# A change to a kernel

A Trainium2 kernel in raw Bass. Each change is traced through the code before it is run; then its result is given, and at the end why.

## The inputs

From the reference program:

~~~python
D_MODEL = 1024
BATCH = 1
SEQ = 256
DEPTH = 2
DEC_BATCH = 8
DEC_SEQ = 1
PAST_LEN = 2048
PAGE_SIZE = 128
POOL_WIDTH = D_MODEL // 2
POOL_WINDOWS = (2, 4, 8, 16)
N_POOL_GROUPS = len(POOL_WINDOWS)
POOL_GROUP = POOL_WIDTH // N_POOL_GROUPS
POOL_STATE = max(POOL_WINDOWS) - 1
SSM_WIDTH = D_MODEL // 2
SSM_GROUP = 16
N_SSM_GROUPS = SSM_WIDTH // SSM_GROUP
SSM_STATE = 64
DT_MIN = 1e-3
DT_MAX = 1e-1
IN_WIDTH = POOL_WIDTH + SSM_WIDTH + 2 * D_MODEL
D_FF = 11 * D_MODEL // 4
N_EXPERTS = 8
TOP_K = 2
D_FF_EXPERT = 7 * D_MODEL // 2
N_DENSE = (DEPTH + 1) // 2
N_MOE = DEPTH // 2
ALPHA = (2.0 * DEPTH) ** 0.25
BETA = (8.0 * DEPTH) ** -0.25
LN_EPS = 1e-5
kernel_name = "hybrid_pool_s5_deepnorm_moe_step"
~~~

The reference program's inputs, by name, type and shape:

~~~text
x_prompt: float32 [1, 256, 1024]
x_sample: float32 [8, 1, 1024]
state_pool: float32 [2, 8, 15, 512]
state_ssm_re: float32 [2, 8, 32, 64]
state_ssm_im: float32 [2, 8, 32, 64]
ln1_g: float32 [2, 1024]
ln1_b: float32 [2, 1024]
w_in: float32 [2, 1024, 3072]
b_in: float32 [2, 3072]
w_pool: float32 [2, 4, 128, 128]
pool_scale: float32 [2, 512]
lambda_re: float32 [2, 32, 64]
lambda_im: float32 [2, 32, 64]
log_dt: float32 [2, 32]
b_re: float32 [2, 32, 64, 16]
b_im: float32 [2, 32, 64, 16]
c_re: float32 [2, 32, 16, 64]
c_im: float32 [2, 32, 16, 64]
d_skip: float32 [2, 32, 16]
w_glu: float32 [2, 512, 512]
b_glu: float32 [2, 512]
w_proj_a: float32 [2, 512, 1024]
w_proj_b: float32 [2, 512, 1024]
w_out: float32 [2, 1024, 1024]
ln2_g: float32 [2, 1024]
ln2_b: float32 [2, 1024]
w_ffn_gate: float32 [1, 1024, 2816]
w_ffn_up: float32 [1, 1024, 2816]
w_ffn_down: float32 [1, 2816, 1024]
w_router: float32 [1, 1024, 8]
b_router: float32 [1, 8]
w_moe_gate: float32 [1, 8, 1024, 3584]
w_moe_up: float32 [1, 8, 1024, 3584]
w_moe_down: float32 [1, 8, 3584, 1024]
~~~

## The kernel

This version passes the check below. Parts that the changes do not touch are left out, as marked.

~~~python
import math
from contextlib import ExitStack
import concourse.bass as bass
from concourse import mybir
F32 = mybir.dt.float32
F32R = mybir.dt.float32r
I32 = mybir.dt.int32
ALU = mybir.AluOpType
ACT = mybir.ActivationFunctionType
AX = mybir.AxisListType
P = 128
D = 1024
KD = D // P
SEQ = 256
NDEC = 8
T = SEQ + NDEC
TILES = ((0, P), (P, P), (2 * P, NDEC))
DEPTH = 2
CHUNK = 8
NCH = SEQ // CHUNK
UC = NCH + NDEC
# ... lines 22 to 26 left out
NG = 32
# ... lines 28 to 32 left out
NFT = FF // P
NE = 8
FE = 7 * D // 2
FCH = 512
NFC = FE // FCH
ALPHA = (2.0 * DEPTH) ** 0.25
# ... lines 39 to 45 left out
NBANK = 8
MAXPASS = 3 * NE
# ... lines 48 to 54 left out
        for key, at in [(("ub", l), PW), (("ua", l), 0)] + [(("gate", l, n), PW + SW + 512 * n) for n in range(4)]:
# ... lines 56 to 75 left out
for _f in range(NFC + 1):
# ... lines 77 to 81 left out
def psum_plan():
    tiles = [(("x", k), "ad"[k % 2]) for k in range(KD)]
# ... lines 84 to 86 left out
    for l in range(DEPTH):
# ... lines 88 to 98 left out
        tiles += [(("pa", l, m), "d") for m in range(KD)]
        tiles += [(("y", l, i), "ad"[i % 2]) for i in range(NG // 4)]
        tiles += [(("yt", l, k), "a") for k in range(4)] + [(("ytd", l), "a"), (("state", l), "a"), (("stated", l), "a")]
        tiles += [(("glu", l, m), "a") for m in range(4)]
        tiles += [(("pb", l, m), "d") for m in range(KD)] + [(("out", l, m), "d") for m in range(KD)]
        tiles += [(("mean", l, 0), "d"), (("var", l, 0), "d")]
        if l == 0:
            for f in range(NFT):
                tiles += [(("fg", f), "a"), (("fu", f), "d")]
                if f == 3:
                    tiles += [(("ct", 1, r), "d") for r in range(2)]
# ... lines 110 to 116 stand in the diff
        self.keys = [k for k, _ in tiles]
        self.filled = {k: i + 1 for i, (k, _) in enumerate(tiles)}
        count = {"a": 0, "d": 0}
        self.emptied = {}
        for k, owner in tiles:
            count[owner] += 1
# ... lines 123 to 143 stand in the diff
            return ctx.enter_context(nc.sbuf_tensor(name, shape, dt))
        def sem(name):
            return ctx.enter_context(nc.semaphore(name))
# ... lines 147 to 153 stand in the diff
        colD = sb("colD", [P, 8])
        dskT = sb("dskT", [GC, DEPTH * NG])
        tiny = sb("tiny", [P, 20, DEPTH * NQ])
        powv = sb("powv", [P, 2, NQ, CHUNK])
        scr = sb("scr", [P, 2, NQ * NCH // 2])
        ident = sb("ident", [P, P])
        tri = sb("tri", [P, P])
        ones = sb("ones", [P, P])
        avg = sb("avg", [P, P])
        iota = sb("iota", [P, P])
        pmask = sb("pmask", [NDEC * PSTATE, 4, NDEC])
# ... lines 165 to 173 left out
        npass_i = sb("npass_i", [1, 1], I32)
# ... lines 175 to 177 left out
        with ExitStack() as early:
            def sb_early(name, shape):
                return early.enter_context(nc.sbuf_tensor(name, shape, F32))
# ... lines 181 to 195 left out
        xg_hi = sb("xg_hi", [P, KD, P], F32R)
        xg_lo = sb("xg_lo", [P, KD, P], F32R)
# ... lines 198 to 203 left out
        hT = wide_t[:, 0:NFT, :]
# ... lines 205 to 219 left out
        def block3(a, x, y, z=None):
            if z is None:
                return part(a, "p (x y) -> p x y", x=x, of=(x, y))
            return part(a, "p (x y z) -> p x y z", x=x, y=y, of=(x, y, z))
        toep = block3(0, NG, P)
        w1T = [block3(4096 + 2048 * r, NQ, P) for r in range(2)]
        vmat = [block3(8192 + 2304 * r, NQ, NPOW, GC) for r in range(2)]
        w1n = [block3(WORK + 2048 * r, NQ, CHUNK, GC) for r in range(2)]
        kern = block3(WORK, NG, P)
        utok = block3(WORK, NG, CHUNK, GC)
        ytok = block3(WORK, CHUNK, NG, GC)
        ucol = block3(WORK + 4096, NG, UC)
        sprev = [block3(WORK + 4096 + NG * UC + NQ * UC * r, NQ, UC) for r in range(2)]
        turned = [r_all[:, 4 * T + 512 * r:4 * T + 512 * r + 512].rearrange("p (q c) -> p q c", q=NQ) for r in range(2)]
        mixed = [wide[:, 20 * T + 512 * r:20 * T + 512 * r + 512].rearrange("p (q c) -> p q c", q=NQ) for r in range(2)]
# ... lines 235 to 258 stand in the diff
        dsk = r_all[0:DEPTH * NG, 3 * P:3 * P + GC]
        iota_i = r_all[:, 4 * P:5 * P].bitcast(I32)
        rows = [spool[0:PSTATE, :], rows_d[:, :]]
        bank = [ctx.enter_context(nc.psum_tensor(f"bank{i}", [P, 512], F32)) for i in range(NBANK)]
        landed = [sem(f"weights_landed{i}") for i in range(RING)]
        used = sem("weights_used")
        filled = sem("tiles_filled")
        emptied = {"a": sem("tiles_emptied_by_act"), "d": sem("tiles_emptied_by_dve")}
        x_in, prm_in, cols_in, layer_in, router_in, lnb_in, stored = map(
            sem, ("x_in", "params_in", "columns_in", "layer_in", "router_in", "lnb_in", "stored"))
        pool_step, dve_step = sem("gpsimd_step"), sem("dve_step")
        const_ready, prm_rows, prm_ready = sem("constants_ready"), sem("prm_rows_ready"), sem("params_transposed")
        exp_arg, exp_ready, trig_arg, trig_ready = map(sem, ("exp_arg", "exp_ready", "trig_arg", "trig_ready"))
        vmat_ready, w1n_ready = sem("vmat_ready"), sem("w1n_ready")
        kern_ready, toep_zero, toep_ready, utok_zero = map(sem, ("kern_ready", "toep_zero", "toep_ready", "utok_zero"))
        udec_ready = sem("udec_ready")
        gelu_arg, gelu_tanh, y_ready, ob_ready, m_ready = map(
            sem, ("gelu_arg", "gelu_tanh", "y_ready", "ob_ready", "merged_ready"))
        centred, squared, std_ready, norm_ready, x_next = map(
            sem, ("centred", "squared", "std_ready", "norm_ready", "x_next"))
        rows_out, states_out = sem("rows_out"), sem("states_out")
        sel_ready, rexp_arg, rexp_ready, npass_ready = map(
# ... lines 281 to 287 stand in the diff
            return bank[tiles.bank[key]]
        def wait_emptied(eng, key):
# ... lines 290 to 296 stand in the diff
            eng.wait_ge(emptied[owner],
                        i * per_pass.count[owner] + (tiles.count[owner] + n - back * per_pass.count[owner]))
        def landed_slot(eng, s, i):
            at = n_plan + s
            eng.wait_ge(landed[at % RING], i * (16 * PER_PASS // RING) + 16 * (at // RING + 1))
# ... lines 302 to 304 left out
        def load_columns(eng, which, signal):
            for at, name, n in which:
                src = w[name].rearrange("l n -> (l n)").rearrange("(r n) -> r n", n=P)[0:n, :]
                eng.dma_start(cols[at:at + n, :], src).then_inc(signal, 16)
        LAYER_DMAS = 10
        def all_passes(eng):
            eng.wait_ge(npass_ready, 1)
            return eng.Fori(0, eng.value_load(npass_i[0:1, 0:1], min_val=NE, max_val=MAXPASS))
        block = ctx.enter_context(nc.Block())
        @block.sync
        def _(sp):
# ... lines 316 to 345 left out
            sp.wait_ge(npass_ready, 1)
            npass = sp.value_load(npass_i[0:1, 0:1], min_val=NE, max_val=MAXPASS)
# ... lines 348 to 352 left out
        def _(pool):
            n_step = 0
            def step(ins):
                nonlocal n_step
                n_step += 1
                ins.then_inc(pool_step, 1)
                pool.wait_ge(pool_step, n_step)
            def ready(ins):
# ... lines 361 to 373 left out
            pool.memset(utok[NCH:UC, :, :, :], 0.0).then_inc(utok_zero, 1)
# ... lines 375 to 395 left out
            for l in range(DEPTH):
                pool.dma_start(pool_s[l, :, 0:PSTATE - 1, :].rearrange("b r n -> b (r n)"),
                               w["state_pool"][l, :, 1:PSTATE, :].rearrange("b r n -> b (r n)")).then_inc(stored, 16)
                if l == 1:
                    toeplitz(l)
                    pool.wait_ge(toep_ready, 16 * CHUNK * 2)
                    pool.memset(utok[NCH:UC, :, :, :], 0.0).then_inc(utok_zero, 1)
# ... lines 403 to 408 left out
                for r, (one, dec) in enumerate(((re_p, re_s), (im_p, im_s))):
                    pool.dma_start(one[l].rearrange("a g p -> (a g p)").rearrange("(q n) -> q n", n=P),
                                   srow_p[:, r, :]).then_inc(states_out, 16)
                    pool.dma_start(dec[l].rearrange("b g p -> (b g p)").rearrange("(q n) -> q n", n=P),
# ... lines 413 to 418 stand in the diff
                pool.wait_ge(y_out, h + 1)
                if m == P:
                    for jl in range(4):
                        pool.dma_start(y_prompt[0].rearrange("(c j) n -> j c n", j=CHUNK)[4 * h + jl],
                                       acc[32 * jl:32 * jl + 32, h, :]).then_inc(stored, 16)
                        n_stored += 1
                else:
                    pool.dma_start(y_sample.rearrange("b o n -> (b o) n"), acc[0:m, h, :]).then_inc(stored, 16)
# ... lines 427 to 431 left out
        def _(act):
# ... lines 433 to 450 left out
            for k in range(0, KD, 2):
                act.activation(xT[:, k, :], tile_in(act, ("x", k))[:, 0:T], ACT.Copy).then_inc(emptied["a"], 1)
# ... lines 453 to 459 left out
            act.activation(tiny[:, 7, :], tiny[:, 5, :], ACT.Sin, bias=consts[:, 1:2], scale=-1.0).then_inc(trig_ready, 1)
            def transposed_w1(l):
                for r in range(2):
                    for i in range(4):
                        act.activation(w1T[r][:, 4 * i:4 * i + 4, :],
                                       tile_in(act, ("w1t", l, r, i))[:, :].rearrange("p (q n) -> p q n", q=4),
                                       ACT.Copy).then_inc(emptied["a"], 1)
            def mixer(l):
                act.wait_ge(prm_ready, 3)
                for m in range(4):
                    ps = tile_in(act, ("ua", l, m))
                    bias = colT[:, C_BIN + 24 * l + m:C_BIN + 24 * l + m + 1]
                    act.activation(udec[:, m, :], ps[:, SEQ:T], ACT.Identity, bias=bias).then_inc(udec_ready, 1)
# ... lines 473 to 475 left out
                for i in range(3):
                    a, b = 12 * i, min(12 * i + 12, NG)
                    act.activation(ucol[:, a:b, :],
                                   tile_in(act, ("ut", l, i))[:, 0:(b - a) * UC].rearrange("p (g c) -> p g c", c=UC),
                                   ACT.Copy).then_inc(emptied["a"], 1)
# ... lines 481 to 483 left out
                for r in range(2):
                    act.activation(sprev[r][:, :, NCH:UC],
                                   tile_in(act, ("h0", l, r))[:, 0:P].rearrange("p (b q) -> p q b", q=NQ),
                                   ACT.Copy).then_inc(emptied["a"], 1)
                for s in range(2):
                    n = (PSTATE, NDEC)[s]
                    act.activation(rows[s], tile_in(act, ("rows", l, s))[0:n, :], ACT.Copy).then_inc(emptied["a"], 1)
                if l == 0:
                    transposed_w1(l)
                for g in range(4):
                    act.activation(oaT[:, g, :], tile_in(act, ("mix", l, g))[:, 0:T], ACT.Copy,
                                   scale=colD[:, 4 * l + g:4 * l + g + 1]).then_inc(emptied["a"], 1)
                for i in range(0, NG // 4, 2):
                    to = ytok.rearrange("p j (q h) c -> p h j q c", h=2)[0:UC, 0, :, 2 * i:2 * i + 4, :]
                    act.activation(to,
                                   tile_in(act, ("y", l, i))[0:UC, :].rearrange("p (g j c) -> p j g c", g=4, j=CHUNK),
                                   ACT.Copy).then_inc(emptied["a"], 1)
                for k in range(4):
                    ps = tile_in(act, ("yt", l, k))
                    act.activation(yT[:, k, 0:SEQ], ps[:, 0:SEQ], ACT.Copy, scale=0.5)
                    act.activation(gel[:, k, 0:SEQ], ps[:, 0:SEQ], ACT.Square, scale=math.sqrt(0.044715)).then_inc(emptied["a"], 1)
                ps = tile_in(act, ("ytd", l))[:, 0:4 * NDEC].rearrange("p (k b) -> p k b", k=4)
                act.activation(yT[:, :, SEQ:T], ps, ACT.Copy, scale=0.5)
                act.activation(gel[:, :, SEQ:T], ps, ACT.Square, scale=math.sqrt(0.044715)).then_inc(emptied["a"], 1)
                if l == 1:
                    act.wait_ge(states_out, 16 * 4)
                act.activation(srow_p[:, :, :], tile_in(act, ("state", l))[0:NQ, 0:2 * P]
                               .rearrange("p (r n) -> p r n", r=2), ACT.Copy).then_inc(emptied["a"], 1)
                act.activation(srow[:, :, :], tile_in(act, ("stated", l))[:, 0:2 * P]
                               .rearrange("p (r n) -> p r n", r=2), ACT.Copy).then_inc(emptied["a"], 1)
# ... lines 514 to 536 left out
            def dense_ffn():
                act.wait_ge(rows_out, 16 * 2)
                load_layer(1)
                for f in range(NFT):
                    if f >= 2:
                        wait_emptied(act, ("fu", f - 2))
                    act.activation(silu_f[:, f % 2, :], tile_in(act, ("fg", f))[:, 0:T], ACT.Silu)\
                        .then_inc(emptied["a"], 1)
                transposed_w1(1)
            mixer(0)
            layer_norm(0, 0)
            dense_ffn()
# ... lines 549 to 570 stand in the diff
                    act.wait_ge(used, i * PER_PASS + (n_plan + s - PAIRS + 1))
                    act.activation(w_hi[s % PAIRS][:, :], ring_slot[:, :], ACT.Copy).then_inc(w_hi_ready, 1)
                def hidden_hi(f):
                    g = (f - 2) % NFC
                    act.wait_ge(used, i * PER_PASS + (n_plan + PASS_SLOTS.index(("down", g, 1)) + 1
                                                      - (PER_PASS if f < 2 else 0)))
                    act.activation(hidT_hi[f % 2][:, :, :], pass_tile_in(act, ("hT", f), i)[:, :]
# ... lines 578 to 583 stand in the diff
                    if (what, h) == ("gate", 1):
# ... lines 585 to 602 stand in the diff
        def _(dve):
            n_step = 0
            def step(ins):
                nonlocal n_step
                n_step += 1
                ins.then_inc(dve_step, 1)
                dve.wait_ge(dve_step, n_step)
            def tt(out, a, b, op):
                return dve.tensor_tensor(out, a, b, op)
# ... lines 612 to 642 left out
            for k in range(1, KD, 2):
                dve.tensor_copy(xT[:, k, :], tile_in(dve, ("x", k))[:, 0:T]).then_inc(emptied["d"], 1)
# ... lines 645 to 739 left out
            def s5_outputs(l):
                c_wait = tiles.emptied[("ct", l, 1)][1]
# ... lines 742 to 747 left out
            def kernel_rows(l):
# ... lines 749 to 756 left out
                wait_emptied(dve, ("kern", l, NG // 4 - 1))
                tt(kern[0:GC, :, 0:GC], kern[0:GC, :, 0:GC], skip, ALU.add).then_inc(kern_ready, 1)
            def pooling(l):
# ... lines 760 to 774 left out
                for g, wd in enumerate(WINDOWS):
# ... lines 776 to 782 left out
                    ins = dve.scalar_tensor_tensor(out=poolT[:, g, SEQ:T], in0=pdec[:, g, :], scalar=1.0 / wd,
# ... lines 784 to 897 left out
            def dense_ffn():
                for f in range(NFT):
                    wait_emptied(dve, ("fg", f))
                    tt(hT[:, f, :], silu_f[:, f % 2, :], tile_in(dve, ("fu", f))[:, 0:T], ALU.mult)\
# ... lines 902 to 907 left out
                        s5_outputs(1)
                    if f == 14:
                        s5_inputs(1)
                kernel_rows(1)
# ... lines 912 to 917 stand in the diff
                ins.then_inc(ready, 1)
            def routing():
                (LG, EQ, SC, BEST, SECOND, SEL, GATE, POS, WAY) = route
                (M1, M2, DIFF, EX, DEN, W1, W2, MX) = small3[0], small3[1], small3[2], small3[3], small3[4], small3[5], \
                    small3[6], small3[7]
                def over_e(v):
                    return v.unsqueeze(2).to_broadcast([P, 3, NE])
                dve.tensor_copy(logit_rows[0:NE, :], tile_in(dve, ("logit",))[0:NE, 0:T]).then_inc(emptied["d"], 1)
# ... lines 926 to 929 left out
                ps = tile_in(dve, ("logits",))
                tt(LG[:, 0:2, :], ps[:, 0:2 * NE].rearrange("p (h e) -> p h e", e=NE),
                   brt[:, :].unsqueeze(1).to_broadcast([P, 2, NE]), ALU.add)
                tt(LG[0:NDEC, 2, :], ps[0:NDEC, 2 * NE:3 * NE], brt[0:NDEC, :], ALU.add).then_inc(emptied["d"], 1)
                wait_emptied(dve, ("logits",))
                for m, one in ((M1, BEST), (M2, SECOND)):
# ... lines 936 to 938 left out
                    step(dve.tensor_reduce(MX, SC, AX.X, ALU.max))
                    step(tt(one, SC, over_e(MX), ALU.is_equal))
                    if one is BEST:
                        step(dve.scalar_tensor_tensor(out=LG, in0=BEST, scalar=-3.0e38, in1=LG, op0=ALU.mult, op1=ALU.add))
                tt(SEL, BEST, SECOND, ALU.add).then_inc(sel_ready, 1)
                tt(DIFF, M2, M1, ALU.subtract).then_inc(rexp_arg, 1)
                dve.memset(pos_of, -1.0)
                dve.memset(gate_of, 0.0)
                dve.memset(POS, 0.0)
                step(dve.memset(sel_of, 0.0))
# ... lines 949 to 954 stand in the diff
                dve.tensor_reduce(MX[:, 0:1], ps[:, 3 * NE:4 * NE], AX.X, ALU.max).then_inc(emptied["d"], 1)
                wait_emptied(dve, ("pos",))
                for c, at in enumerate(rounds):
                    ins = dve.tensor_scalar(pos_of[:, :, at], POS, float(-P * c), None, ALU.add)
                step(ins)
                slots(pick, sel_of, 0, pick_ready)
                step(dve.tensor_scalar(DEN[:, 0:1], MX[:, 0:1], float(P), float(NE), ALU.is_gt, ALU.mult))
                step(dve.tensor_scalar(DEN[:, 1:2], MX[:, 0:1], float(2 * P), float(NE), ALU.is_gt, ALU.mult))
                step(tt(DEN[:, 0:1], DEN[:, 0:1], DEN[:, 1:2], ALU.add))
                dve.tensor_scalar(npass_i[0:1, 0:1], DEN[0:1, 0:1], float(NE), None, ALU.add).then_inc(npass_ready, 1)
                dve.wait_ge(npass_ready, 1)
                dve.wait_ge(rexp_ready, 1)
                step(dve.tensor_scalar(DEN, EX, 1.0, None, ALU.add))
                step(dve.reciprocal(W1, DEN))
                step(tt(W2, EX, W1, ALU.mult))
                tt(BEST, BEST, over_e(W1), ALU.mult)
# ... lines 971 to 984 stand in the diff
                    m = TILES[h][1]
                    part_ = acc[0:m, h, 512 * half:512 * half + 512]
                    tt(part_, part_, pass_tile_in(dve, ("scatter", s), i)[0:m, :], ALU.add).then_inc(emptied["d"], 1)
            def one_pass(i):
                def hidden_lo(f):
                    dve.wait_ge(hidT_hi_ready, i * NFC + (f + 1))
                    tt(hidT_lo[f % 2][:, :, :], pass_tile_in(dve, ("hT", f), i)[:, :]
                       .rearrange("p (f s) -> p f s", f=4), hidT_hi[f % 2][:, :, :], ALU.subtract)\
                        .then_inc(emptied["d"], 1)
                for s in range(PER_PASS):
# ... lines 995 to 1005 stand in the diff
                    if (what, h) == ("gate", 1) and f > 0:
                        hidden_lo(f - 1)
                    if (what, h) == ("up", 1):
                        wait_pass_emptied(dve, ("g", f), i)
# ... lines 1010 to 1022 stand in the diff
                step(dve.memset(mv, 1.0))
                for h, (_, m) in enumerate(TILES):
                    for half in range(2):
                        ins = dve.bn_stats(stats[0:m, h, 6 * half:6 * half + 6], acc[0:m, h, 512 * half:512 * half + 512])
                    step(ins)
                    step(dve.bn_aggr(mv[0:m, h, :], stats[0:m, h, :]))
                dve.tensor_scalar(VAR, mv[:, :, 1], EPS, None, ALU.add).then_inc(fvar_ready, 1)
                dve.wait_ge(fstd_ready, 1)
                step(dve.reciprocal(Y, STD))
                rsqrt(Y, None, VAR, TMP)
                dve.wait_ge(lnb_in, 32)
                for h, (_, m) in enumerate(TILES):
                    row = acc[0:m, h, :]
                    step(dve.tensor_scalar(row, row, mv[0:m, h, 0:1], Y[0:m, h:h + 1], ALU.subtract, ALU.mult))
                    step(tt(row, row, lnb[0:m, 0, :], ALU.mult))
                    tt(row, row, lnb[0:m, 1, :], ALU.add).then_inc(y_out, 1)
            angles()
            s5_tables(0)
            mixer(0)
# ... lines 1042 to 1055 stand in the diff
            def mm(out, lhsT, rhs, start, stop, signal=None):
                ins = pe.matmul(out, lhsT, rhs, start=start, stop=stop, skip_group_check=True)
                if signal is not None:
                    ins.then_inc(signal, 1)
                elif owed[0]:
                    ins.then_inc(used, 1)
                    owed[0] = 0
                return ins
            def turn_over(out, in_, n, signal=None, at=0):
                ins = pe.transpose(out, in_, ident[at:at + n, at:at + n])
                if signal is not None:
# ... lines 1067 to 1070 left out
            def claim(key):
                i = tiles.filled[key] - 1
                if i >= NBANK:
                    wait_emptied(pe, tiles.keys[i - NBANK])
                return bank[tiles.bank[key]]
            def slot(key):
                i = slot_of[key]
                _, _, k, n = plan[i]
# ... lines 1079 to 1136 left out
            def mixer(l):
# ... lines 1138 to 1203 left out
                for i in range(NG // 4):
                    ps = claim(("y", l, i))
                    half = i % 2
# ... lines 1207 to 1214 left out
                wait_emptied(pe, ("y", l, NG // 4 - 2))
                wait_emptied(pe, ("y", l, NG // 4 - 1))
# ... lines 1217 to 1241 left out
            def keep_warm(key, n):
                wait_emptied(pe, key)
                for _ in range(n):
                    mm(bank[tiles.bank[key]][:, 0:P], ident[:, :], ident[:, :], True, True)
# ... lines 1246 to 1305 left out
            for i in range(6):
                h, half = i // 2, i % 2
                at, m = TILES[h]
                ps = claim(("xtok", i))
                for kk in range(4):
                    turn_over(ps[0:m, P * kk:P * kk + P], xT[:, 4 * half + kk, at:at + m], P, filled if kk == 3 else None)
            pe.wait_ge(sel_ready, 1)
            pe.wait_ge(const_ready, 11)
            ps = claim(("pos",))
            for h in range(4):
                m = TILES[h][1] if h < 3 else P
                for hh in range(min(h + 1, 3)):
                    mk = TILES[hh][1]
                    mat = tri if hh == h else ones
                    mm(ps[0:m, NE * h:NE * h + NE], mat[0:mk, 0:m], route[5][0:mk, hh, :], hh == 0, hh == min(h, 2),
                       filled if h == 3 and hh == 2 else None)
# ... lines 1322 to 1338 stand in the diff
                at = same.index(key)
                wait_pass_emptied(pe, same[at - 1], i, back=int(at == 0))
                return bank[b]
            def split_slot(what, f, h, i):
                s = PASS_SLOTS.index((what, f, h))
                pe.wait_ge(w_lo_ready, i * PER_PASS + (s + 1))
                k = 2 if what == "down" else 4
                return [v[s % PAIRS][:, :].rearrange("p (k n) -> p k n", k=k) for v in (w_hi, w_lo)]
            def mm_split(out, x, wt, start, stop, signal, ends_slot):
                mm(out, x[0], wt[0], start, False)
                mm(out, x[0], wt[1], False, False)
                mm(out, x[1], wt[0], False, stop, through(signal) if ends_slot else signal)
# ... lines 1351 to 1361 stand in the diff
                    ps = claim_in_pass((name, f), i)
                    for h in range(2):
                        wt = split_slot(what, f, h, i)
                        for kk in range(4):
                            k = 4 * h + kk
                            mm_split(ps[:, :], (xg_hi[:, k, :], xg_lo[:, k, :]), (wt[0][:, kk, :], wt[1][:, kk, :]),
                                     k == 0, k == KD - 1, filled if k == KD - 1 else None, kk == 3)
                def hidden_transposed(f):
                    wait_pass_emptied(pe, ("u", f), i)
                    ps = claim_in_pass(("hT", f), i)
                    for n in range(4):
                        turn_over(ps[:, P * n:P * n + P], hid_e[f % 2][:, P * n:P * n + P], P, filled if n == 3 else None)
                def down(f):
# ... lines 1375 to 1377 left out
                    wait_pass_emptied(pe, ("hT", f), i)
                    steps = [(h, kk, n) for h in range(2) for kk in range(2) for n in range(2)]
                    if f == NFC - 1:
                        steps = [(h, kk, n) for n in range(2) for h in range(2) for kk in range(2)]
                    wt = [None, None]
                    for h, kk, n in steps:
                        if wt[h] is None:
                            wt[h] = split_slot("down", f, h, i)
                        k = 2 * h + kk
                        end = f == NFC - 1 and k == 3
# ... lines 1388 to 1413 stand in the diff
            with pe.Fori(0, npass) as i:
                one_pass(i)
            scatter(npass)
_OUTS = [(1, SEQ, D), (NDEC, 1, D), (DEPTH, 1, PSTATE, PW), (DEPTH, 1, NG, NS), (DEPTH, 1, NG, NS),
         (DEPTH, NDEC, PSTATE, PW), (DEPTH, NDEC, NG, NS), (DEPTH, NDEC, NG, NS)]
def kernel(**inputs):
    import numpy as _np
    import concourse.bacc as _bacc
    from concourse.bass_utils import run_bass_kernel_spmd as _run
# ... lines 1423 to 1432 left out
~~~

## The check

Each version is built for the chip and then run in the instruction-level simulator with its race detector on. The run must end, and the outputs must be finite and agree with the reference within bounds. A version can fail by a data race, a semaphore race, a deadlock, NaN or inf, wrong values, a read of memory that it has not written, or a refusal by the build. The simulator fills memory that was never written with NaN and refuses most reads of bytes that still belong to an earlier tile.

## Change 1, to the kernel above

~~~diff
--- before.py
+++ after.py
@@ -110,7 +110,6 @@
             tiles += s5_matrices(1)
             tiles += [(("down", m), "d") for m in range(KD)] + [(("mean", l, 1), "d"), (("var", l, 1), "d")]
     tiles += [(("logit",), "d"), (("logits",), "d")] + [(("xtok", i), "a") for i in range(6)] + [(("pos",), "d")]
-    tiles += [(("gather0", 0), "d"), (("gather0", 1), "d")]
     return tiles
 class Tiles:
     def __init__(self, tiles):
@@ -123,21 +122,35 @@
             self.emptied[k] = (owner, count[owner])
         self.count = count
         self.bank = {k: i % NBANK for i, k in enumerate(self.keys)}
-PASS_TILES = [(("scatter", _s), "d", (7, 6, 4, 5)[_s % 4]) for _s in range(6)]
-for _f in range(NFC):
-    PASS_TILES += [(("g", _f), "a", 2 * (_f % 2)),
-                   (("hT", _f - 1), "d", 6 + (_f - 1) % 2) if _f > 0 else (("spread",), "a", 7),
+PASS_TILES = [(("g", 0), "a", 0)]
+PASS_TILES += [(("scatter", _s), "d", (7, 6, 4, 5, 2, 3)[_s]) for _s in range(6)]
+PASS_TILES += [(("u", 0), "d", 1), (("spread",), "d", 7)]
+for _f in range(1, NFC):
+    PASS_TILES += [(("g", _f), "a", 2 * (_f % 2)), (("hT", _f - 1), "d", 6 + (_f - 1) % 2),
                    (("u", _f), "d", 2 * (_f % 2) + 1)]
-PASS_TILES += [(("hT", NFC - 1), "d", 6 + (NFC - 1) % 2), (("gather", 0), "d", 2), (("gather", 1), "d", 3)]
-PASS_TILES += [(("ye", 0), "a", 4), (("ye", 1), "d", 5)]
+PASS_TILES += [(("hT", NFC - 1), "d", 6 + (NFC - 1) % 2)]
+CARRIED = [(("gather", 0), "d", 2), (("gather", 1), "d", 3), (("ye", 0), "d", 4), (("ye", 1), "d", 5)]
+class PassTiles:
+    def __init__(self):
+        order = PASS_TILES + CARRIED
+        self.keys = [k for k, _, _ in order]
+        self.bank = {k: b for k, _, b in order}
+        self.filled = {k: i + 1 for i, k in enumerate(self.keys)}
+        self.count = {"a": 0, "d": len(CARRIED)}
+        self.emptied = {}
+        for k, owner, _ in PASS_TILES:
+            self.count[owner] += 1
+            self.emptied[k] = (owner, self.count[owner])
+        for i, (k, owner, _) in enumerate(CARRIED):
+            self.emptied[k] = (owner, self.count[owner] + i + 1)
 def trunk_kernel(nc, w, outs):
     y_prompt, y_sample, pool_p, re_p, im_p, pool_s, re_s, im_s = outs
     plan = weight_plan(w)
     n_plan = len(plan)
     slot_of = {key: i for i, (key, _, _, _) in enumerate(plan)}
     tiles = Tiles(psum_plan())
-    per_pass = Tiles([(k, owner) for k, owner, _ in PASS_TILES])
-    pass_bank = {k: b for k, _, b in PASS_TILES}
+    per_pass = PassTiles()
+    pass_bank = per_pass.bank
     assert PER_PASS % RING == 0
     with ExitStack() as ctx:
         def sb(name, shape, dt=F32):
@@ -147,7 +160,17 @@
         ring = [sb(f"weights{i}", [P, SLOT]) for i in range(RING)]
         WORK = 8 * 1024 + 2 * NQ * NPOW * GC
         prod_size = NQ * NPOW * GC
-        ssm = sb("ssm", [P, WORK + 4096 + 2 * NG * UC])
+        SSM = WORK + 4096 + 2 * NG * UC
+        with ExitStack() as shared:
+            ssm = shared.enter_context(nc.sbuf_tensor("ssm", [P, SSM], F32))
+        xtok_hi = sb("xtok_hi", [P, 3, D], F32R)
+        xtok_lo = sb("xtok_lo", [P, 3, D], F32R)
+        y_hi = sb("y_hi", [P, D], F32R)
+        y_lo = sb("y_lo", [P, D], F32R)
+        pick = sb("pick", [P, 3, P], F32R)
+        spread = sb("spread", [P, 3 * P], F32R)
+        ROUTER = 2 * 3 * D + 2 * D + 2 * 3 * P
+        sb("rest_of_ssm", [P, SSM - ROUTER])
         prmT = sb("prmT", [P, 96])
         colT = sb("colT", [P, C_END])
         colH = sb("colH", [P, C_END])
@@ -235,24 +258,22 @@
         gel = block3(WORK + 4096, 4, T)
         std4 = block3(WORK + 4096, 4, T)
         silu_f = block3(WORK + 4096 + 4 * T, 2, T)
-        xtok = block3(0, 3, D)
-        acc = block3(3072, 3, D)
-        silu_e = [ssm[:, 7168 + 512 * i:7680 + 512 * i] for i in range(2)]
-        hid_e = [ssm[:, 8192 + 512 * i:8704 + 512 * i] for i in range(2)]
-        y_e = ssm[:, 10240:11264]
-        pick = block3(11264, 3, P)
-        pickg = block3(11648, 3, P)
-        logit_rows = ssm[:, 16000:16000 + T]
-        spread = ssm[:, 12032:12032 + T]
+        acc = block3(8960, 3, D)
+        silu_e = [ssm[:, 12032 + 512 * i:12544 + 512 * i] for i in range(2)]
+        hid_e = [ssm[:, 13056 + 512 * i:13568 + 512 * i] for i in range(2)]
+        pickg = block3(14080, 3, P)
+        lnb = block3(14464, 2, D)
         NR = MAXPASS + 1
-        pos_of = block3(12800, 3, NR)
-        sel_of = block3(12900, 3, NR)
-        gate_of = block3(13000, 3, NR)
-        lnb = block3(13312, 2, D)
-        route = [block3(15400 + 24 * i, 3, NE) for i in range(9)]
-        small3 = [ssm[:, 15700 + 4 * i:15703 + 4 * i] for i in range(16)]
-        stats = block3(15800, 3, 12)
-        mv = block3(15840, 3, 2)
+        pos_of = block3(17960, 3, NR)
+        sel_of = block3(18040, 3, NR)
+        gate_of = block3(18120, 3, NR)
+        route = [block3(18200 + 24 * i, 3, NE) for i in range(9)]
+        small3 = [ssm[:, 18420 + 4 * i:18423 + 4 * i] for i in range(16)]
+        stats = block3(18500, 3, 12)
+        mv = block3(18540, 3, 2)
+        gslot = ssm[:, 18560:18561]
+        logit_rows = ssm[:, 18600:18600 + T]
+        assert 8960 == ROUTER
         prm = r_all[0:96, 0:P]
         dtrow = r_all[0:96, P:P + 2]
         cols = r_all[0:C_END, 2 * P:3 * P]
@@ -281,7 +302,10 @@
             sem, ("sel_ready", "router_exp_arg", "router_exp_ready", "npass_ready"))
         pick_ready, pickg_ready = sem("pick_ready"), sem("pickg_ready")
         w_hi_ready, w_lo_ready = sem("w_hi_ready"), sem("w_lo_ready")
-        xg_hi_ready, hidT_hi_ready, scatter_zero = map(sem, ("xg_hi_ready", "hidT_hi_ready", "scatter_zero"))
+        xg_hi_ready, hidT_hi_ready = map(sem, ("xg_hi_ready", "hidT_hi_ready"))
+        router_zero, gslot_zero = map(sem, ("router_tiles_zero", "gslot_zero"))
+        xtok_hi_ready, xtok_lo_ready, xtok_lo_of_pool, y_hi_ready, spread_ready = map(
+            sem, ("xtok_hi_ready", "xtok_lo_ready", "xtok_lo_of_pool", "y_hi_ready", "spread_ready"))
         fvar_ready, fstd_ready, y_out = sem("final_var"), sem("final_std"), sem("final_y")
         def tile_in(eng, key):
             eng.wait_ge(filled, tiles.filled[key])
@@ -290,7 +314,11 @@
             owner, n = tiles.emptied[key]
             eng.wait_ge(emptied[owner], n)
         def pass_tile_in(eng, key, i):
-            eng.wait_ge(filled, i * len(per_pass.keys) + (len(tiles.keys) + per_pass.filled[key]))
+            eng.wait_ge(filled, i * len(per_pass.keys) + (len(tiles.keys) + len(CARRIED) + per_pass.filled[key]))
+            return bank[pass_bank[key]]
+        def carried_tile_in(eng, key, i):
+            eng.wait_ge(filled, i * len(per_pass.keys)
+                        + (len(tiles.keys) + len(CARRIED) + per_pass.filled[key] - len(per_pass.keys)))
             return bank[pass_bank[key]]
         def wait_pass_emptied(eng, key, i, back=0):
             owner, n = per_pass.emptied[key]
@@ -413,6 +441,19 @@
                                    srow[:, r, :]).then_inc(states_out, 16)
                 n_stored += 1
             pool.wait_ge(x_next, 3 * KD)
+            pool.memset(xtok_hi[:, 2, :].bitcast(F32), 0.0).then_inc(router_zero, 1)
+            pool.memset(xtok_lo[:, 2, :].bitcast(F32), 0.0).then_inc(router_zero, 1)
+            pool.memset(pick[:, 2, :].bitcast(F32), 0.0).then_inc(router_zero, 1)
+            pool.memset(spread[:, :].bitcast(F32), 0.0).then_inc(router_zero, 1)
+            pool.memset(y_hi[:, :].bitcast(F32), 0.0).then_inc(router_zero, 1)
+            pool.memset(y_lo[:, :].bitcast(F32), 0.0).then_inc(router_zero, 1)
+            pool.wait_ge(router_zero, 6)
+            for i in range(3, 6):
+                h, half = i // 2, i % 2
+                m, at = TILES[h][1], slice(512 * half, 512 * half + 512)
+                pool.wait_ge(emptied["a"], tiles.count["a"] - 6 + (i - 2))
+                pool.tensor_tensor(xtok_lo[0:m, h, at], acc[0:m, h, at], xtok_hi[0:m, h, at], ALU.subtract)\
+                    .then_inc(xtok_lo_of_pool, 1)
             for i, name in enumerate(("ln2_g", "ln2_b")):
                 pool.dma_start(lnb[:, i, :], w[name][DEPTH - 1].partition_broadcast(P)).then_inc(lnb_in, 16)
             for h, (_, m) in enumerate(TILES):
@@ -549,22 +590,34 @@
             layer_norm(0, 1)
             mixer(1)
             layer_norm(1, 0)
-            for i in range(6):
+            def token_rows(i):
                 h, half = i // 2, i % 2
                 m = TILES[h][1]
-                ps, at = tile_in(act, ("xtok", i)), slice(512 * half, 512 * half + 512)
-                act.activation(xtok[0:m, h, at], ps[0:m, :], ACT.Copy).then_inc(emptied["a"], 1)
+                return slice(0, m), h, slice(512 * half, 512 * half + 512), tile_in(act, ("xtok", i))[0:m, :]
+            act.wait_ge(router_zero, 1)
+            for i in range(6):
+                p, h, at, ps = token_rows(i)
+                act.activation(xtok_hi[p, h, at], ps, ACT.Copy).then_inc(xtok_hi_ready, 1)
+                if i >= 3:
+                    act.activation(acc[p, h, at], ps, ACT.Copy).then_inc(emptied["a"], 1)
+            act.wait_ge(xtok_lo_ready, 3)
+            for i in range(3):
+                p, h, at, ps = token_rows(i)
+                act.activation(acc[p, h, at], ps, ACT.Copy).then_inc(emptied["a"], 1)
             act.wait_ge(rexp_arg, 1)
             act.activation(small3[3], small3[2], ACT.Exp).then_inc(rexp_ready, 1)
-            wait_emptied(act, ("xtok", 5))
-            for h, (_, m) in enumerate(TILES):
-                act.activation(acc[0:m, h, :], xtok[0:m, h, :], ACT.Copy)
-            def gathered_hi(ps, n):
-                act.activation(xg_hi[:, 4 * n:4 * n + 4, :], ps[:, :].rearrange("p (k s) -> p k s", k=4), ACT.Copy)\
-                    .then_inc(xg_hi_ready, 1)
             act.wait_ge(rows_out, 16 * 2 * DEPTH)
-            for n in range(2):
-                gathered_hi(tile_in(act, ("gather0", n)), n)
+            def gathered_hi(i):
+                for n in range(2):
+                    ps = carried_tile_in(act, ("gather", n), i)
+                    act.activation(xg_hi[:, 4 * n:4 * n + 4, :], ps[:, :].rearrange("p (k s) -> p k s", k=4), ACT.Copy)\
+                        .then_inc(xg_hi_ready, 1)
+            def output_hi(i):
+                for n in range(2):
+                    if n == 0:
+                        act.wait_ge(gslot_zero, 1)
+                    act.activation(y_hi[:, 512 * n:512 * n + 512], carried_tile_in(act, ("ye", n), i)[:, :], ACT.Copy,
+                                   scale=gslot).then_inc(y_hi_ready, 1)
             def one_pass(i):
                 def weights_hi(s):
                     ring_slot = landed_slot(act, s, i)
@@ -578,6 +631,10 @@
                                    .rearrange("p (f s) -> p f s", f=4), ACT.Copy).then_inc(hidT_hi_ready, 1)
                 for s, (what, f, h) in enumerate(PASS_SLOTS):
                     weights_hi(s)
+                    if s == 0:
+                        gathered_hi(i)
+                    if s == 1:
+                        output_hi(i)
                     if s < 2:
                         continue
                     what, f, h = PASS_SLOTS[s - 2]
@@ -585,18 +642,17 @@
                         wait_pass_emptied(act, ("u", (f - 2) % NFC), i, back=int(f < 2))
                         act.activation(silu_e[f % 2], pass_tile_in(act, ("g", f), i)[:, :], ACT.Silu)\
                             .then_inc(emptied["a"], 1)
-                        if f == 0:
-                            act.activation(spread, pass_tile_in(act, ("spread",), i)[:, 0:T], ACT.Copy)\
-                                .then_inc(emptied["a"], 1)
-                        else:
+                        if f > 0:
                             hidden_hi(f - 1)
+                    if (what, f, h) == ("up", 0, 1):
+                        act.activation(spread[:, 0:T], pass_tile_in(act, ("spread",), i)[:, 0:T], ACT.Sign)\
+                            .then_inc(spread_ready, 1)
                 hidden_hi(NFC - 1)
-                for n in range(2):
-                    gathered_hi(pass_tile_in(act, ("gather", n), i), n)
-                act.activation(y_e[:, 0:512], pass_tile_in(act, ("ye", 0), i)[:, :], ACT.Copy, scale=1.0 / ALPHA)\
-                    .then_inc(emptied["a"], 1)
-            with all_passes(act) as i:
+            act.wait_ge(npass_ready, 1)
+            npass = act.value_load(npass_i[0:1, 0:1], min_val=NE, max_val=MAXPASS)
+            with act.Fori(0, npass) as i:
                 one_pass(i)
+            output_hi(npass)
             act.wait_ge(fvar_ready, 1)
             act.activation(small3[11], small3[10], ACT.Sqrt).then_inc(fstd_ready, 1)
         @block.vector
@@ -912,6 +968,8 @@
                 residual(("down",), 1.0 / ALPHA)
                 layer_norm(0, 1)
             def slots(out, weight, i, ready):
+                if ready is pick_ready:
+                    dve.wait_ge(router_zero, 3)
                 for h, (_, m) in enumerate(TILES):
                     ins = dve.tensor_scalar(out[0:m, h, :], iota[0:m, :], pos_of[0:m, h, bass.ds(i, 1)],
                                             weight[0:m, h, bass.ds(i, 1)], ALU.is_equal, ALU.mult)
@@ -949,6 +1007,12 @@
                 rounds = [slice(NE * c, NE * c + NE) for c in range(3)]
                 for at in rounds:
                     dve.tensor_copy(sel_of[:, :, at], SEL)
+                for i in range(3):
+                    h, half = i // 2, i % 2
+                    m, at = TILES[h][1], slice(512 * half, 512 * half + 512)
+                    dve.wait_ge(xtok_hi_ready, i + 1)
+                    tt(xtok_lo[0:m, h, at], tile_in(dve, ("xtok", i))[0:m, :], xtok_hi[0:m, h, at], ALU.subtract)\
+                        .then_inc(xtok_lo_ready, 1)
                 ps = tile_in(dve, ("pos",))
                 dve.tensor_copy(POS[:, 0:2, :], ps[:, 0:2 * NE].rearrange("p (h e) -> p h e", e=NE))
                 dve.tensor_copy(POS[0:NDEC, 2, :], ps[0:NDEC, 2 * NE:3 * NE])
@@ -971,14 +1035,21 @@
                 step(tt(SECOND, SECOND, over_e(W2), ALU.mult))
                 step(tt(GATE, BEST, SECOND, ALU.add))
                 for at in rounds:
-                    dve.tensor_copy(gate_of[:, :, at], GATE)
-                dve.memset(spread, 0.0)
-                dve.memset(y_e, 0.0).then_inc(scatter_zero, 1)
-            def gathered_lo(ps, n, count):
-                dve.wait_ge(xg_hi_ready, count)
-                at = slice(4 * n, 4 * n + 4)
-                tt(xg_lo[:, at, :], ps[:, :].rearrange("p (k s) -> p k s", k=4), xg_hi[:, at, :], ALU.subtract)\
-                    .then_inc(emptied["d"], 1)
+                    dve.tensor_scalar(gate_of[:, :, at], GATE, 1.0 / ALPHA, None, ALU.mult)
+                dve.memset(gslot, 0.0).then_inc(gslot_zero, 1)
+                dve.wait_ge(gslot_zero, 1)
+            def gathered_lo(i):
+                for n in range(2):
+                    dve.wait_ge(xg_hi_ready, i * 2 + (n + 1))
+                    at = slice(4 * n, 4 * n + 4)
+                    tt(xg_lo[:, at, :], carried_tile_in(dve, ("gather", n), i)[:, :].rearrange("p (k s) -> p k s", k=4),
+                       xg_hi[:, at, :], ALU.subtract).then_inc(emptied["d"], 1)
+            def output_lo(i):
+                for n in range(2):
+                    at = slice(512 * n, 512 * n + 512)
+                    dve.wait_ge(y_hi_ready, i * 2 + (n + 1))
+                    dve.scalar_tensor_tensor(out=y_lo[:, at], in0=carried_tile_in(dve, ("ye", n), i)[:, :], scalar=gslot,
+                                             in1=y_hi[:, at], op0=ALU.mult, op1=ALU.subtract).then_inc(emptied["d"], 1)
             def scattered(i, steps):
                 for s in steps:
                     h, half = s % 3, s // 3
@@ -995,11 +1066,16 @@
                     dve.wait_ge(w_hi_ready, i * PER_PASS + (s + 1))
                     tt(w_lo[s % PAIRS][:, :], ring[(n_plan + s) % RING][:, :], w_hi[s % PAIRS][:, :], ALU.subtract)\
                         .then_inc(w_lo_ready, 1)
-                    if s < 3:
-                        scattered(i, (2 * s, 2 * s + 1))
+                    if s == 0:
+                        gathered_lo(i)
                     if s == 1:
+                        output_lo(i)
                         wait_pass_emptied(dve, ("spread",), i, back=1)
                         slots(pickg, gate_of, i, pickg_ready)
+                    if s == 3:
+                        scattered(i, (0, 1))
+                    if s == 4:
+                        scattered(i, (2, 3, 4, 5))
                     if s < 2:
                         continue
                     what, f, h = PASS_SLOTS[s - 2]
@@ -1010,13 +1086,13 @@
                         wait_pass_emptied(dve, ("hT", (f - 2) % NFC), i, back=int(f < 2))
                         tt(hid_e[f % 2], silu_e[f % 2], pass_tile_in(dve, ("u", f), i)[:, :], ALU.mult)\
                             .then_inc(emptied["d"], 1)
+                        if f == 0:
+                            dve.wait_ge(spread_ready, i + 1)
+                            dve.tensor_reduce(gslot, pass_tile_in(dve, ("spread",), i)[:, 0:T], AX.X, ALU.max)\
+                                .then_inc(emptied["d"], 1)
                         if f == 2:
                             slots(pick, sel_of, i + 1, pick_ready)
                 hidden_lo(NFC - 1)
-                for n in range(2):
-                    gathered_lo(pass_tile_in(dve, ("gather", n), i), n, i * 2 + (n + 3))
-                dve.tensor_scalar(y_e[:, 512:1024], pass_tile_in(dve, ("ye", 1), i)[:, :], 1.0 / ALPHA, None, ALU.mult)\
-                    .then_inc(emptied["d"], 1)
             def final_norm(n_done):
                 VAR, STD, Y, TMP = small3[10], small3[11], small3[12], small3[13]
                 dve.wait_ge(emptied["d"], n_done)
@@ -1042,14 +1118,13 @@
             dense_ffn()
             mixer(1)
             routing()
-            gathered_lo(tile_in(dve, ("gather0", 0)), 0, 1)
-            gathered_lo(tile_in(dve, ("gather0", 1)), 1, 2)
             dve.wait_ge(npass_ready, 1)
             npass = dve.value_load(npass_i[0:1, 0:1], min_val=NE, max_val=MAXPASS)
             with dve.Fori(0, npass) as i:
                 one_pass(i)
+            output_lo(npass)
             scattered(npass, range(6))
-            final_norm(npass * per_pass.count["d"] + (tiles.count["d"] + 6))
+            final_norm(npass * per_pass.count["d"] + (tiles.count["d"] + len(CARRIED) + 6 - 2))
         @block.tensor
         def _(pe):
             owed = [0]
@@ -1322,17 +1397,22 @@
             def gather_tile(ps, n):
                 for kk in range(4):
                     k = 4 * n + kk
-                    for h, (_, m) in enumerate(TILES):
-                        mm(ps[:, P * kk:P * kk + P], xtok[0:m, h, P * k:P * k + P], pick[0:m, h, :],
-                           h == 0, h == 2, filled if kk == 3 and h == 2 else None)
-            keep_warm(("xtok", 5), 8)
+                    for h in range(3):
+                        for x in (xtok_hi, xtok_lo):
+                            mm(ps[:, P * kk:P * kk + P], x[:, h, P * k:P * k + P], pick[:, h, :],
+                               h == 0 and x is xtok_hi, h == 2 and x is xtok_lo,
+                               filled if kk == 3 and h == 2 and x is xtok_lo else None)
+            keep_warm(("logits",), 8)
+            for owner in "ad":
+                pe.wait_ge(emptied[owner], tiles.count[owner])
+            pe.wait_ge(router_zero, 6)
+            pe.wait_ge(xtok_lo_ready, 3)
+            pe.wait_ge(xtok_lo_of_pool, 3)
             pe.wait_ge(pick_ready, 1)
             for n in range(2):
-                gather_tile(claim(("gather0", n)), n)
-            keep_warm(("xtok", 5), 10)
-            for owner in "ad":
-                pe.wait_ge(emptied[owner], tiles.count[owner])
-            pe.wait_ge(scatter_zero, 1)
+                gather_tile(bank[pass_bank[("gather", n)]], n)
+            for n in range(2):
+                mm(bank[pass_bank[("ye", n)]][:, :], spread[:, 0:P], y_hi[:, 512 * n:512 * n + 512], True, True, filled)
             def claim_in_pass(key, i):
                 b = pass_bank[key]
                 same = [k for k in per_pass.keys if pass_bank[k] == b]
@@ -1351,11 +1431,12 @@
             def scatter(i):
                 for s in range(6):
                     h, half = s % 3, s // 3
-                    at, m = TILES[h]
                     if h == 0:
                         wait_pass_emptied(pe, ("ye", half), i, back=1)
                     ps = claim_in_pass(("scatter", s), i)
-                    mm(ps[0:m, :], spread[:, at:at + m], y_e[:, 512 * half:512 * half + 512], True, True, filled)
+                    for y in (y_hi, y_lo):
+                        mm(ps[:, :], spread[:, P * h:P * h + P], y[:, 512 * half:512 * half + 512], y is y_hi, y is y_lo,
+                           filled if y is y_lo else None)
             def one_pass(i):
                 def products(name, f):
                     what = {"g": "gate", "u": "up"}[name]
@@ -1388,26 +1469,27 @@
                         mm_split(bank[4 + n][:, :], (hidT_hi[f % 2][:, k, :], hidT_lo[f % 2][:, k, :]),
                                  [v[:, kk, 512 * n:512 * n + 512] for v in wt[h]], f == 0 and k == 0, end,
                                  filled if end else None, kk == 1 and n == 1)
-                scatter(i)
                 wait_pass_emptied(pe, ("gather", 1), i, back=1)
                 for f in range(NFC):
                     products("g", f)
+                    if f == 0:
+                        scatter(i)
+                    else:
+                        hidden_transposed(f - 1)
+                    products("u", f)
                     if f == 0:
                         pe.wait_ge(pickg_ready, i + 1)
                         ps = claim_in_pass(("spread",), i)
                         for h, (at, m) in enumerate(TILES):
                             turn_over(ps[:, at:at + m], pickg[0:m, h, :], m, filled if h == 2 else None)
                     else:
-                        hidden_transposed(f - 1)
-                    products("u", f)
-                    if f > 0:
                         down(f - 1)
                 hidden_transposed(NFC - 1)
                 pe.wait_ge(pick_ready, i + 2)
                 for n in range(2):
                     gather_tile(claim_in_pass(("gather", n), i), n)
                 down(NFC - 1)
-                mm(bank[pass_bank[("scatter", 0)]][0:1, 0:1], ident[0:1, 0:1], ident[0:1, 0:1], True, True)
+                mm(bank[pass_bank[("scatter", 0)]][:, 0:2], spread[:, 0:P], pick[:, 0, 0:2], True, True)
                 assert not owed[0]
             pe.wait_ge(npass_ready, 1)
             npass = pe.value_load(npass_i[0:1, 0:1], min_val=NE, max_val=MAXPASS)
~~~

### Trace

1. Hunks in order.
 - `psum_plan` loses both `gather0` tiles.
 - `PASS_TILES` now begins with `g0`, then `scatter` 0–5 on banks 7,6,4,5,2,3, then `u0` and `spread`. `CARRIED` holds gather 0/1 (banks 2,3) and ye 0/1 (banks 4,5). `PassTiles` replaces `Tiles` for the pass.
 - `ssm` is released, and `xtok_hi/lo`, `y_hi/lo`, `pick`, `spread` and `rest_of_ssm` take its bytes; views are moved.
 - New semaphores: `router_zero`, `gslot_zero`, `xtok_hi_ready`, `xtok_lo_ready`, `xtok_lo_of_pool`, `y_hi_ready`, `spread_ready`. `scatter_zero` goes.
 - `pass_tile_in` gains `len(CARRIED)`; `carried_tile_in` is new.
 - GpSimd: six memsets and three subtracts.
 - ScalarE: token rows, `gathered_hi`, `output_hi`, the `Sign` spread, a tail `output_hi(npass)`.
 - VectorE: xtok low parts, `gslot`, `gathered_lo`, `output_lo`, scattered moved to s = 3, 4, a tail `output_lo(npass)`, a new `final_norm` count.
 - TensorE: split gathers, prologue tiles, scatter after `products("g", 0)`, a new dummy matmul.

2. Space. `vmat` steps by 2304, so NQ·NPOW·GC = 2304 and WORK = 8192 + 4608 = 12800. SSM = 12800 + 4096 + 2·32·40 = 19456. ROUTER = 6144 + 2048 + 768 = 8960, which is what the assert demands. The new tensors and `rest_of_ssm` sum to SSM, so the footprint does not grow. The views run `acc` 8960–12032, `silu_e` to 13056, `hid_e` to 14080, `pickg` to 14464, `lnb` to 16512, `pos_of` 17960–18035, `sel_of` to 18115, `gate_of` to 18195, `route` to 18416, `small3` to 18483, `stats` to 18536, `mv` to 18546, `gslot` 18560, `logit_rows` to 18864. None overlap.

3. Do the memsets hit live mixer data? `pool.wait_ge(x_next, 3 * KD)` stands ahead of them, after layer 1's mixer matmuls have fed that norm. ScalarE waits `router_zero` 1 before writing `xtok_hi`; `slots` waits 3 before `pick`; TensorE waits 6. The increments come from one GpSimd stream in the order written, so each threshold names its memset.

4. Can `xtok` evacuation race or hang? ScalarE takes tiles 0–5, VectorE subtracts tile i (i < 3) after `xtok_hi_ready` i+1, and ScalarE rereads tiles 0–2 only after `xtok_lo_ready` 3. GpSimd reads `acc` and `xtok_hi`, both SBUF, after `emptied["a"]` reaches count−6+(i−2); ScalarE empties 3,4,5 first, giving +1,+2,+3. GpSimd has no PSUM operand. TensorE waits for `xtok_lo_of_pool` 3, so the reads precede any scatter into `acc`.

5. Is the float32r zeroing through `bitcast(F32)` legal ahead of the prologue matmul? The Trainium skill does not say; no finding rests on it.

6. Counts for one pass. NFC = 3584/512 = 7. `filled` order in TensorE: g0, scatter 0–5, u0, spread, then g f, hT f−1, u f for f = 1..6, hT6, gather 0/1, ye 0/1. That is the `keys` order: 1 + 6 + 2 + 18 + 1 + 4, so L = 32. With N = `len(tiles.keys)`, the prologue makes N+4, and `carried_tile_in` at i = 0 for gather 0 wants N + 29 − 32 + 4 = N+1. It is met.

7. `emptied["d"]` for one pass. `count["d"]` starts at 4, then 6 scatter + u0 + spread + 6·(hT, u) + hT6 = 21, so C = 25. VectorE empties gather 0/1 at s = 0, ye 0/1 at s = 1, scatter at s = 3, 4, u0 and spread at s = 5. Relative values 1–4, 5–10, 11, 12 match. With back=1, ye 0 needs i·C + D + 3 (D = `tiles.count["d"]`), ye 1 needs +4. `gathered_lo` then `output_lo` supply +1..+4 in a pass, so first, middle and last loop trips are satisfied.

8. Can the first trip stall around scatter? TensorE's six scatter tiles lie on six banks. Their predecessors are hT5, hT6, ye 0, ye 1, gather 0, gather 1 with back=1, all emptied by s = 1 or in the previous pass. VectorE reaches s = 3 without needing scatter. `spread` on bank 7 waits scatter 0, emptied at s = 3. The loop itself turns.

9. `gslot`: VectorE rewrites it after `spread_ready` i+1, which ScalarE raises after its `output_hi(i)` reads. The later read in pass i+1 follows ye of pass i, which TensorE could fill only after later VectorE emptyings. The `Sign` write to `spread` waits for the spread tile, issued by TensorE after the scatter reads; the skill's TensorE page says matmuls start and complete in program order. No race there.

10. Tail after n = npass passes. VectorE runs `output_lo(npass)` without `gathered_lo`. The sum stands at n·C + D after the loop; `output_lo` gives two increments, hence n·C + D + 2. TensorE runs `scatter(npass)`, whose first act is `wait_pass_emptied(pe, ("ye", half), i, back=1)` with half 0. Its target is n·C + (D + (25 + 3) − 25) = n·C + D + 3. Does anything give the third? VectorE's next instruction is in `scattered(npass, range(6))`, which waits on `pass_tile_in(dve, ("scatter", 0), npass)`, that is, on TensorE filling scatter 0. TensorE is waiting for +3 and fills nothing. The two wait on each other.

11. Is it independently broken on `filled`? `filled["scatter", 0]` is 2 because `g0` is now key 1, but no `g0` is computed in the tail. VectorE's waits are n·L + N + 4 + 2 … + 7, while TensorE's six scatter tiles could bring at most +6. The last scatter would wait for ever even without step 10.

12. `final_norm` waits n·C + D + 4 + 6 − 2 = +8, which equals 2 + 6; that constant recognises the two missing gather increments, but the wait in `scatter` does not. No other engine increments `emptied["d"]` in the printed lines, and the tail `scatter(npass)` directly follows the loop.

13. Forecast: the passes should run, then TensorE and VectorE should block each other in the tail on every schedule, ScalarE waiting behind on `fvar_ready`. A builder objection to float32r zeroing is the only earlier alternative, and nothing printed supports it. Deadlock ranks first.

Verdict before the run: it deadlocks (chance of passing: 4 in 100).

### Result

The version deadlocked.

~~~text
DeadlockException: Deadlock detected!
simulate(): machine quiescent with 7 timeline(s) still parked — deadlock:
  Core 0: DVE waits for PE, PE waits for DVE.
  The program has branches, so an instruction said to be still to come may never run.
  Core 0: DVE is stuck at I-3715 (TensorTensor, kernel.py:667): tiles_filled (Sem107) is 534 and must be >= 536. PE I-7701 (Matmult, kernel.py:1132) would add 1, but comes 2 instructions after I-7698, where PE is stuck; 5 more instructions would add to it.
  Core 0: PE is stuck at I-7698 (RegisterAlu, just before kernel.py:1132): tiles_emptied_by_dve (Sem109) is 336 and must be >= 337. DVE I-3715 (TensorTensor, kernel.py:667) would add 1, but DVE is stuck at it; 5 more instructions would add to it.
  Core 0: PL is stuck at I-1249 (DMACopy, kernel.py:463): final_y (Sem164) is 0 and must be >= 1. DVE I-3775 (TensorTensor, kernel.py:667) would add 1, but comes 31 instructions after I-3715, where DVE is stuck; 2 more instructions would add to it.
  Core 0: ACT is stuck at I-2099 (Activation, kernel.py:657): final_var (Sem162) is 0 and must be >= 1. DVE I-3758 (TensorScalarPtr, kernel.py:1105) would add 1, but comes 22 instructions after I-3715, where DVE is stuck.
  Core 0: SP is stuck at I-7739 (EventSemaphore): barrier_Pool_Activation_PE_DVE_SP_release (Sem97) is 0 and must be >= 1. PL I-7742 (EventSemaphore) would add 4, but comes 13 instructions after I-1249, where PL is stuck.
~~~

## Trying a fix

Steps 10 and 11 found it: PE holds at `tiles_emptied_by_dve` 336, needing 337; DVE's `tiles_filled` wait stands at 534, needing 536. The tail must drain both gather tiles and supply the missing `g0` fill; this keeps the pass numbering. Step 12's constant then loses its -2.

~~~diff
--- before.py
+++ after.py
@@ -653,4 +653,5 @@
             with act.Fori(0, npass) as i:
                 one_pass(i)
+            gathered_hi(npass)
             output_hi(npass)
             act.wait_ge(fvar_ready, 1)
@@ -1123,7 +1124,8 @@
             with dve.Fori(0, npass) as i:
                 one_pass(i)
+            gathered_lo(npass)
             output_lo(npass)
             scattered(npass, range(6))
-            final_norm(npass * per_pass.count["d"] + (tiles.count["d"] + len(CARRIED) + 6 - 2))
+            final_norm(npass * per_pass.count["d"] + (tiles.count["d"] + len(CARRIED) + 6))
         @block.tensor
         def _(pe):
@@ -1496,4 +1498,5 @@
             with pe.Fori(0, npass) as i:
                 one_pass(i)
+            mm(claim_in_pass(("g", 0), npass)[:, 0:P], ident[:, :], ident[:, :], True, True, filled)
             scatter(npass)
 _OUTS = [(1, SEQ, D), (NDEC, 1, D), (DEPTH, 1, PSTATE, PW), (DEPTH, 1, NG, NS), (DEPTH, 1, NG, NS),
~~~

Gather and ye drains now give +1 to +4, so both scatter halves start. The bank 0 matmul fills +1 after `g6` is emptied, and the six scatters fill +2 to +7, as VectorE expects. `final_norm` needs +10, which four drains and six additions give. No space is added. The remaining risk is a wrong value or race in code after the tail that the deadlock hid; the closed counts outweigh it. Chance of passing: 84 in 100.

The patched version passed the check.

The run confirms that the tail now closes in the simulator: the `gather` drains, the `g0` fill and the `final_norm` count together pass; the patched version was not run on a chip. No hunk was tested alone. The patch cures the fault and keeps the change. It gives up a little: the tail casts and subtracts two gather tiles whose `xg_hi` and `xg_lo` no later matmul reads, and it adds one matmul without a reader.

## Why change 1 failed

The tail's waits on `filled` and `emptied["d"]` are absolute counts built on whole passes, so either the tail supplies each increment that its targets count, or those targets have to be lowered. Moving the emptying of the carried tiles into the next trip leaves the share of the gather tiles owed after the last trip, and putting `g0` ahead of the scatter tiles leaves one fill owed as well.

In the earlier kernel the loop body emptied `gather` and `ye` itself, and the scatter tiles were the first keys of a pass, so the tail's counts closed. A chip would hang too, since engines synchronise through these semaphores.

The trace in hindsight. Step 10 decided it, and it holds. Step 11 named a second fault in the same tail, the missing `g0` fill; that holds too, and the patched version supplies it with the added matmul. Step 5's doubt about zeroing float32r through a bitcast is settled as far as build and simulator go, since the patched version passed; the chip is not run. Step 3 rests partly on left-out mixer lines.

To carry over. When a loop's filling or emptying steps are reordered or shifted into the next trip and absolute semaphore counts drive the waits, recount the tail after the last trip: a step that the tail skips still counts in every target numbered after it, unless that target is lowered.
